# Two-layer modulated trunk: multi-scale attention, gated linear attention and gated feed-forward

A Trainium2 kernel in Tile, and a series of changes to it. Each change is traced through the code, then its result is given.

The kernel keeps the residual stream in `x_all` and runs layer 0 (eight head pairs of dilated, biased attention) and layer 1 (chunked gated linear attention), each followed by a gated feed-forward block. `split` loads a weight block into a `raw` slot and cuts it into `whi` and `wlo` tiles, and `mm3` adds three products of high and low parts in PSUM. Modulation vectors come from `ada_chunk`, which shares the `raw` slots and is traced between the other stages. PSUM is handed out as eight banks under tags `p`, `s` and `t` with 2, 3 and 3 slots. Tile derives the semaphores from the accesses and makes a tile wait when all slots of its tag are held, while `issue_after` and `behind` add only issue order.

## The inputs

The reference program's inputs, by name, type and shape:

~~~text
x: float32 [1, 256, 1024]
c: float32 [1, 1024]
w_in_a: float32 [1, 1024, 9216]
w_out_a: float32 [1, 1024, 1024]
rel_bias: float32 [32, 48]
w_in_b: float32 [1, 1024, 3088]
w_gate_b: float32 [1, 16, 512]
b_gate_b: float32 [1, 512]
gnorm_b: float32 [1, 256]
w_out_b: float32 [1, 1024, 1024]
norm_mix: float32 [2, 1024]
norm_ffn: float32 [2, 1024]
w_ada: float32 [2, 1024, 6144]
b_ada: float32 [2, 6144]
w_up: float32 [2, 1024, 5632]
conv_w: float32 [2, 3, 5632]
conv_b: float32 [2, 5632]
w_down: float32 [2, 2816, 1024]
norm_final: float32 [1024]
~~~

## The kernel

This version passes the check below.

~~~python
import math
from contextlib import ExitStack, contextmanager
import numpy as np
import concourse.bass as bass
import concourse.tile as tile
from concourse import mybir
from concourse.masks import make_identity
from concourse._compat import with_exitstack
F32 = mybir.dt.float32
EXP_LN = "natural_log_exp_and_others"
F32R = mybir.dt.float32r
U32 = mybir.dt.uint32
AF = mybir.ActivationFunctionType
ALU = mybir.AluOpType
P = 128
D = 1024
T = 256
KT = D // P
E = 64
NPAIR = 8
NG = 3
FF = 2816
NFF = FF // P
NH_B = 4
CH = 64
EPS = 1e-6
NEG = -1e30
CONFIGS = ((128, 1), (512, 4), (2048, 16))
N_BUCKETS = 32
MAX_DISTANCE = 2048
ROWS = ((0, 512), (2, 256), (1, 256))
NROW = 1024
BCOLS = 2 * P + T + 1
C_BADA = 0
C_NMIX = C_BADA + 96
C_NFFN = C_NMIX + 16
C_NFIN = C_NFFN + 16
C_CW = C_NFIN + 8
C_CB = C_CW + 2 * 3 * 44
C_BG = C_CB + 2 * 44
C_GN = C_BG + 4
C_END = C_GN + 2
ADA_ORDER = [x for kt in range(KT) for x in ((0, kt), (1, kt))]
ADA_ORDER += [(2, kt) for kt in range(KT)]
ADA_ORDER += [x for kt in range(KT) for x in ((3, kt), (4, kt))]
ADA_ORDER += [(5, kt) for kt in range(KT)]
@with_exitstack
def trunk(ctx: ExitStack, tc: tile.TileContext, I, out):
    nc = tc.nc
    PSUM = bass.MemoryType.PSUM
    const = ctx.enter_context(tc.tile_pool(name="const", bufs=1))
    state = ctx.enter_context(tc.tile_pool(name="state", bufs=1))
    wraw = ctx.enter_context(tc.tile_pool(name="wraw", bufs=4))
    wspl = ctx.enter_context(tc.tile_pool(name="wspl", bufs=3))
    tmp = ctx.enter_context(tc.tile_pool(name="tmp", bufs=3))
    psum = ctx.enter_context(tc.tile_pool(name="psum", bufs=2, space=PSUM))
    dram = ctx.enter_context(tc.tile_pool(name="dram", bufs=1, space=bass.MemoryType.DRAM))
    cycle = iter("pstpstst" * 1000)
    def bank(name="ps", tag=None):
        tag = tag or next(cycle)
        return psum.tile([P, 512], F32, tag=tag, name=name, bufs={"p": 2, "s": 3, "t": 3}[tag])
    mm = nc.tensor.matmul
    def exp_ln_after(last):
        with tc.issue_after(last.ins):
            nc.scalar.preload_act_table_set(EXP_LN)
    c_row = wspl.tile([P, 2048], F32, tag="whi", name="c_row")
    nc.sync.dma_start(c_row[:1, :D], I["c"])
    x_all = state.tile([P, KT, T], F32, name="x_all")
    x = [x_all[:, kt, :] for kt in range(KT)]
    for i in range(2):
        nc.sync.dma_start(x_all[:, 4 * i : 4 * i + 4, :], I["xT"][:, 4 * i : 4 * i + 4, :])
    small = const.tile([P, C_END], F32, name="small")
    nc.sync.dma_start(small, I["small"])
    def col(at):
        return small[:, at : at + 1]
    ones_row = const.tile([1, P], F32, name="ones_row")
    nc.vector.memset(ones_row, 1.0)
    ones_d = const.tile([P, P], F32, name="ones_d")
    nc.vector.memset(ones_d, 1.0 / D)
    ones_v = const.tile([P, P], F32, name="ones_v")
    nc.vector.memset(ones_v, 1.0 / 256)
    eps = const.tile([P, 1], F32, name="eps")
    nc.vector.memset(eps, EPS)
    ident = const.tile([P, P], F32, name="ident")
    make_identity(nc, ident)
    c_bc = const.tile([P, D], F32, name="c_bc")
    for n in range(2):
        ps = bank("cb", "t")
        mm(ps, ones_row, c_row[:1, 512 * n : 512 * n + 512], start=True, stop=True)
        silu = nc.scalar.activation(c_bc[:, 512 * n : 512 * n + 512], ps, AF.Silu)
    exp_ln_after(silu)
    mod = {}
    def ada_chunk(l, n, engines="vv"):
        raw = wraw.tile([P, 2048], F32, tag="raw", name="ada_raw")
        nc.sync.dma_start(raw, I["w_ada"][l, n])
        for s in range(2):
            piece, kt = ADA_ORDER[2 * n + s]
            dot = tmp.tile([P, 1], F32, tag="dot", name="dot", bufs=4)
            w = raw[:, D * s : D * s + D]
            if engines[s] == "v":
                nc.vector.tensor_tensor_reduce(
                    w, w, c_bc, op0=ALU.mult, op1=ALU.add, scale=1.0, scalar=0.0, accum_out=dot,
                )
            else:
                nc.gpsimd.tensor_tensor(w, w, c_bc, op=ALU.mult)
                nc.scalar.activation(w, w, AF.Identity, accum_out=dot)
            m = state.tile([P, 1], F32, tag=f"mod{l}{piece}{kt}", name="mod")
            b = col(C_BADA + 48 * l + 8 * piece + kt)
            if piece in (1, 4):
                g = col((C_NMIX if piece == 1 else C_NFFN) + 8 * l + kt)
                sc = tmp.tile([P, 1], F32, tag="sc", name="sc", bufs=4)
                nc.vector.tensor_scalar(sc, dot, b, 1.0, op0=ALU.add, op1=ALU.add)
                nc.vector.tensor_tensor(m, sc, g, op=ALU.mult)
            else:
                nc.vector.tensor_tensor(m, dot, b, op=ALU.add)
            mod[l, piece, kt] = m
    last_load = [None]
    def split(src, n, pool=True, dmas=1):
        raw = wraw.tile([P, 2048], F32, tag="raw", name="raw")
        for i in range(dmas):
            c = slice(n * i // dmas, n * (i + 1) // dmas)
            last_load[0] = nc.sync.dma_start(raw[:, c], src[:, c])
        hi = wspl.tile([P, 2048], F32R, tag="whi", name="whi")
        lo = wspl.tile([P, 2048], F32R, tag="wlo", name="wlo")
        for i in range(0, n, n // 2):
            c = slice(i, i + n // 2)
            nc.scalar.copy(hi[:, c], raw[:, c])
        cuts = [0, n // 2, n] if not pool else [0, 3 * n // 8, 3 * n // 4, n]
        for i, (a, b) in enumerate(zip(cuts, cuts[1:])):
            eng = nc.gpsimd if i == 2 else nc.vector
            eng.tensor_tensor(lo[:, a:b], raw[:, a:b], hi[:, a:b].bitcast(F32), op=ALU.subtract)
        return hi, lo
    def mm3(ps, a, b, start, stop):
        mm(ps, a[0], b[0], start=start, stop=False)
        mm(ps, a[0], b[1], start=False, stop=False)
        mm(ps, a[1], b[0], start=False, stop=stop)
    def hpart(name, dt, n=KT):
        return [state.tile([P, T], dt, tag=f"{name}{k}", name=name) for k in range(n)]
    def rstd_of(squares, ones, tag=None):
        ps = bank("ms", tag)
        for i, sq in enumerate(squares):
            mm(ps[:, :T], ones, sq, start=(i == 0), stop=(i == len(squares) - 1))
        ln = tmp.tile([P, T], F32, tag="ln", name="ln", bufs=2)
        nc.scalar.activation(ln, ps[:, :T], AF.Ln, bias=eps[:, 0:1])
        r = tmp.tile([P, T], F32, tag="rstd", name="rstd", bufs=2)
        nc.scalar.activation(r, ln, AF.Exp, scale=-0.5)
        return r
    sums = {}
    def add_square(kt):
        sq = tmp.tile([P, T], F32, tag="sq", name="sq")
        i = nc.scalar.activation(sq, x[kt], AF.Square)
        if kt in (0, KT - 1):
            sums[kt > 0] = sq
        else:
            acc = tmp.tile([P, T], F32, tag="sqacc", name="sqacc")
            (nc.gpsimd if kt < 6 else nc.vector).tensor_tensor(acc, sums[0], sq, op=ALU.add)
            sums[0] = acc
        if kt < 6:
            squared[0] = i
    h_hi, h_lo = hpart("hhi", F32R), hpart("hlo", F32R)
    def by_residue(ap):
        return ap.rearrange("p (i r) -> p r i", r=2)
    def in_order(ap):
        return ap.rearrange("p (r i) -> p i r", r=2)
    def grouped(ap):
        return ap.rearrange("p (r i) -> p r i", r=2)
    chain = {}
    squared = [None, None]
    @contextmanager
    def behind(*those):
        with ExitStack() as st:
            for i in those:
                st.enter_context(tc.issue_after(i.ins))
            yield
    def normed(l, sub, squares=None):
        r = rstd_of(squares or [sums[0], sums[1]], ones_d)
        for kt in range(KT):
            xr = tmp.tile([P, T], F32, tag="xr", name="xr")
            a, sh = mod[l, 3 * sub + 1, kt], mod[l, 3 * sub, kt]
            nc.vector.scalar_tensor_tensor(xr, x[kt], a[:, 0:1], r, op0=ALU.mult, op1=ALU.mult)
            src, hi, lo = xr[:, :], h_hi[kt][:, :], h_lo[kt][:, :]
            if (l, sub) == (0, 0):
                src, hi, lo = by_residue(src), grouped(hi), grouped(lo)
            i = nc.scalar.activation(hi, src, AF.Identity, bias=sh[:, 0:1])
            j = nc.vector.scalar_tensor_tensor(
                lo, src, sh[:, 0:1], hi.bitcast(F32), op0=ALU.add, op1=ALU.subtract
            )
            chain[kt] = i, j
        return [(h_hi[kt], h_lo[kt]) for kt in range(KT)]
    def residual(l, sub, kt, ps):
        g = mod[l, 3 * sub + 2, kt]
        i = nc.vector.scalar_tensor_tensor(x[kt], ps, g[:, 0:1], x[kt], op0=ALU.mult, op1=ALU.add)
        if kt < 6:
            squared[1] = i
    def parts(w, at, n=P):
        return w[0][:, at : at + n], w[1][:, at : at + n]
    tab = const.tile([33, 48], F32, name="tab")
    nc.sync.dma_start(tab[:32, :], I["rel_bias"])
    nc.vector.memset(tab[32:33, :], 1.0)
    oh = wspl.tile([P, 2048], F32, tag="whi", name="oh")
    nc.sync.dma_start(oh[:33, :NROW], I["onehot"])
    rows = wspl.tile([P, 2048], F32, tag="wlo", name="rows")
    rows_d = dram.tile([16, NROW], F32, name="rows_d")
    at_pool = tc.tile_pool(name="att", bufs=2)
    att = at_pool.__enter__()
    def load_bias(u):
        b = att.tile([P, 2, BCOLS], F32, tag="bias", name="bias")
        r = rows_d[:, :]
        for hh in range(2):
            at = r.offset + (2 * u + hh) * NROW
            src = bass.AP(r.tensor, at, [[2, P], [1, T + 1]])
            nc.sync.dma_start(b[:, hh, 2 * P :], src)
            src = bass.AP(r.tensor, at + 512, [[1, P], [256, 2], [1, P]])
            nc.sync.dma_start(b[:, hh, 0 : 2 * P].rearrange("p (g x) -> p g x", g=2), src)
        return b
    sq = att.tile([P, KT, T], F32, tag="bias", name="sq")
    nc.vector.tensor_tensor(sq[:, 0:4, :], x_all[:, 0:4, :], x_all[:, 0:4, :], op=ALU.mult)
    nc.scalar.activation(sq[:, 4:8, :], x_all[:, 4:8, :], AF.Square)
    for n in (4, 2, 1):
        nc.vector.tensor_tensor(sq[:, 0:n, :], sq[:, 0:n, :], sq[:, n : 2 * n, :], op=ALU.add)
    squares = [sq[:, 0, :]]
    at = 0
    for g, n in ROWS:
        ps = bank("rows", "s")
        c = slice(at, at + n)
        mm(ps[:16, :n], tab[:, 16 * g : 16 * g + 16], oh[:33, c], start=True, stop=True)
        nc.scalar.copy(rows[:16, c], ps[:16, :n])
        at += n
    w0 = []
    for kt in range(KT):
        ada_chunk(0, kt)
        w0.append(split(I["w0"][kt], 15 * P, dmas=2))
        if kt == 5:
            with tc.issue_after(last_load[0].ins):
                nc.sync.dma_start(rows_d, rows[:16, :NROW])
    h = normed(0, 0, squares=squares)
    o_hi, o_lo = [], []
    rest = [(0, n) for n in range(8, 24)] + [(1, n) for n in range(24)]
    def next_ada():
        if rest:
            ada_chunk(*rest.pop(0))
    def attend(u, q, k, v, bias):
        p_t = []
        for hh in range(2):
            e = slice(E * hh, E * hh + E)
            p = att.tile([P, 2, 512], F32, tag="prob", name="prob")
            m = tmp.tile([P, 8], F32, tag="m", name="m")
            b = bias[:, hh, :]
            for n in range(2):
                s = bank("s", "s")
                mm(s[:, 0:T], q[0][e, P * n : P * n + P], k[0][e, :], start=True, stop=True)
                for g in (1, 2):
                    c = slice(P * n, P * n + P)
                    mm(s[:, P * g + P : P * g + 2 * P], q[g][e, c], k[g][e, c], start=True, stop=True)
                first = BCOLS - 2 + n
                back = bass.AP(b.tensor, b.offset + first, [b.ap[0], [T - 1 - first, 2], [-1, T]])
                nc.vector.tensor_tensor_reduce(
                    p[:, n, :].rearrange("p (a b) -> p a b", a=2), s.rearrange("p (a b) -> p a b", a=2), back,
                    op0=ALU.add, op1=ALU.max, scale=1.0, scalar=-3e38, accum_out=m[:, n : n + 1],
                )
            nc.vector.tensor_scalar(m[:, 2:4], m[:, 0:2], -1.0, None, op0=ALU.mult)
            for n in range(2):
                nc.scalar.activation(p[:, n, :], p[:, n, :], AF.Exp, bias=m[:, 2 + n : 3 + n],
                                     accum_out=m[:, 4 + n : 5 + n])
            nc.vector.reciprocal(m[:, 6:8], m[:, 4:6])
            dg = att.tile([P, 2, P], F32, tag="dg", name="dg")
            for n in range(2):
                nc.vector.tensor_scalar(dg[:, n, :], ident, m[:, 6 + n : 7 + n], None, op0=ALU.mult)
            pt = att.tile([P, 2, 512], F32, tag="pt", name="pt")
            for n in range(2):
                t = bank("t", "t")
                for j in range(2):
                    keys = by_residue(p[:, j, 0:T])[:, n, :]
                    mm(t[:, P * j : P * j + P], keys, dg[:, j, :], start=True, stop=True)
                for g in (1, 2):
                    mm(t[:, P * g + P : P * g + 2 * P], p[:, n, P * g + P : P * g + 2 * P], dg[:, n, :],
                       start=True, stop=True)
                (nc.vector.tensor_copy if n else nc.scalar.copy)(pt[:, n, :], t)
            p_t.append(pt)
        po = bank("po", "t")
        for n in range(2):
            for hh in range(2):
                mm(po[E * hh : E * hh + E, :T], v[n][:, E * hh : E * hh + E], p_t[hh][:, n, 0:T],
                   start=(n == 0), stop=False)
        for n in range(2):
            for g in (1, 2):
                for hh in range(2):
                    mm(po[E * hh : E * hh + E, P * n : P * n + P],
                       v[n][:, P * g + E * hh : P * g + E * hh + E],
                       p_t[hh][:, n, P * g + P : P * g + 2 * P], start=False, stop=(n == 1 and g == 2))
        hi = att.tile([P, T], F32R, tag=f"ohi{u}", name="ohi", bufs=1)
        lo = att.tile([P, T], F32R, tag=f"olo{u}", name="olo", bufs=1)
        src, hv, lv = in_order(po[:, :T]), *(z.rearrange("p (i r) -> p i r", r=2) for z in (hi, lo))
        nc.scalar.copy(hv, src)
        nc.vector.tensor_tensor(lv, src, hv.bitcast(F32), op=ALU.subtract)
        o_hi.append(hi)
        o_lo.append(lo)
    def evacuate(q, k, g, pq, pk):
        nc.scalar.mul(q[g], pq, 0.125)
        if g == 0:
            nc.vector.tensor_copy(k[g].rearrange("p (i r) -> p i r", r=2), in_order(pk))
        else:
            nc.vector.tensor_copy(k[g], pk)
    for u in range(NPAIR):
        with tc.issue_after(last_load[0].ins):
            bias = load_bias(u)
        q = [att.tile([P, T], F32, tag=f"q{g}", name="q") for g in range(NG)]
        k = [att.tile([P, T], F32, tag=f"k{g}", name="k") for g in range(NG)]
        v = [att.tile([P, NG * P], F32, tag=f"v{t}", name="v") for t in range(2)]
        if u == 0:
            b0 = [bank("pqk", tg) for tg in "ssspp"]
            pqk = [b[:, T * i : T * i + T] for b in b0[:3] for i in range(2)]
            pv = b0[3:]
            b1 = [bank("pqk", "t") for _ in range(3)]
            pqk1 = [b[:, T * i : T * i + T] for b in b1 for i in range(2)]
            for kt in range(KT):
                s, e = kt == 0, kt == KT - 1
                for i in range(2 * NG):
                    mm3(pqk[i][:, :T], parts(w0[kt], P * i), h[kt], s and i % 2 == 0, e and i % 2 == 1)
                wv = parts(w0[kt], 6 * P, NG * P)
                for t in range(2):
                    ht = [y[:, P * t : P * t + P] for y in h[kt]]
                    mm3(pv[t][:, : NG * P], ht, wv, s, e)
                for i in range(2 * NG):
                    mm3(pqk1[i], parts(w0[kt], 9 * P + P * i), h[kt], s and i % 2 == 0, e and i % 2 == 1)
        if u < 2:
            for g in range(NG):
                evacuate(q, k, g, (pqk, pqk1)[u][2 * g], (pqk, pqk1)[u][2 * g + 1])
        else:
            for g in range(NG):
                w = split(I["wqk"][u - 2, g], 2048)
                pqk = bank("pqk", "p")
                pq, pk = pqk[:, :T], pqk[:, T:]
                for kt in range(KT):
                    s, e = kt == 0, kt == KT - 1
                    mm3(pq[:, :T], parts(w, 2 * P * kt), h[kt], s, False)
                    mm3(pk[:, :T], parts(w, 2 * P * kt + P), h[kt], False, e)
                evacuate(q, k, g, pq, pk)
        if u > 0:
            pv = [bank("pv", "p") for _ in range(2)]
            for half in range(2):
                w = split(I["wv"][u - 1, half], 1536)
                for k4 in range(4):
                    kt = 4 * half + k4
                    wv = parts(w, 384 * k4, 384)
                    for t in range(2):
                        ht = [y[:, P * t : P * t + P] for y in h[kt]]
                        mm3(pv[t][:, :384], ht, wv, kt == 0, kt == KT - 1)
        nc.scalar.copy(v[0], pv[0][:, :384])
        nc.vector.tensor_copy(v[1], pv[1][:, :384])
        attend(u, q, k, v, bias)
        if 0 < u < NPAIR - 1:
            for n in range(3):
                next_ada()
    o = list(zip(o_hi, o_lo))
    def project(src, o, l, sub):
        for n in range(4):
            w = split(src[n], 2048)
            ps = [bank("py", "ppst"[n])] * 2
            if n == 3:
                ps[1] = bank("py", "s")
            order = [(kt, i) for kt in range(KT) for i in range(2)]
            if n == 3:
                order.sort(key=lambda x: x[1])
            for kt, i in order:
                mm3(ps[i][:, T * i : T * i + T], parts(w, 2 * P * kt + P * i), o[kt],
                    kt == 0 and (n == 3 or i == 0), kt == KT - 1 and (n == 3 or i == 1))
            for i in range(2):
                residual(l, sub, 2 * n + i, ps[i][:, T * i : T * i + T])
                add_square(2 * n + i)
    project(I["w_out_a"], o, 0, 0)
    at_pool.__exit__(None, None, None)
    def ffn(l):
        h = normed(l, 1)
        with tc.tile_pool(name=f"ffn{l}", bufs=2) as pool:
            g_hi = [pool.tile([P, T], F32R, tag=f"ghi{i}", name="ghi", bufs=1) for i in range(NFF)]
            g_lo = [pool.tile([P, T], F32R, tag=f"glo{i}", name="glo", bufs=1) for i in range(NFF)]
            for i in range(NFF):
                with behind(*((), chain[3], chain[7])[min(i, 2)]):
                    w = split(I["w_up"][l, i], 2048)
                pab = bank("pab")
                pu = [pab[:, :T], pab[:, T:]]
                for kt in range(KT):
                    for s in range(2):
                        mm3(pu[s][:, :T], parts(w, 2 * P * kt + P * s), h[kt], kt == 0 and s == 0, kt == KT - 1 and s == 1)
                ab = []
                for s in range(2):
                    f = i + NFF * s
                    cw = [col(C_CW + 132 * l + 44 * j + f) for j in range(3)]
                    r = pool.tile([P, T], F32, tag=f"r{s}", name="r")
                    u = pu[s]
                    nc.scalar.activation(r, u[:, :T], AF.Identity, scale=cw[2], bias=col(C_CB + 44 * l + f))
                    nc.vector.scalar_tensor_tensor(r[:, 1:T], u[:, 0 : T - 1], cw[1], r[:, 1:T],
                                                   op0=ALU.mult, op1=ALU.add)
                    nc.vector.scalar_tensor_tensor(r[:, 2:T], u[:, 0 : T - 2], cw[0], r[:, 2:T],
                                                   op0=ALU.mult, op1=ALU.add)
                    ab.append(r)
                sa = pool.tile([P, T], F32, tag="sa", name="sa")
                silu = nc.scalar.activation(sa, ab[0], AF.Silu)
                g32 = pool.tile([P, T], F32, tag="g32", name="g32")
                nc.vector.tensor_tensor(g32, sa, ab[1], op=ALU.mult)
                nc.scalar.copy(g_hi[i], g32)
                nc.vector.tensor_tensor(g_lo[i], g32, g_hi[i].bitcast(F32), op=ALU.subtract)
                if i % (3, 5)[l] == 2 and i < 20:
                    with behind(*chain[7]):
                        next_ada()
            exp_ln_after(silu)
            for f2 in range(0, KT, 2):
                pd = [bank("pd") for _ in range(2)]
                for half, f in ((0, 0), (0, 1), (1, 0), (1, 1)):
                    w = split(I["w_down"][l, f2 + f, half], 11 * P)
                    for j in range(11):
                        i = 11 * half + j
                        mm3(pd[f][:, :T], parts(w, P * j), (g_hi[i], g_lo[i]), i == 0, i == NFF - 1)
                for f in range(2):
                    residual(l, 1, f2 + f, pd[f][:, :T])
                    add_square(f2 + f)
                    if l == 0 and f2 < 6:
                        next_ada()
    ffn(0)
    gl_pool = tc.tile_pool(name="gla", bufs=1)
    gla = gl_pool.__enter__()
    def gt(shape, name, dt=F32, bufs=1, tag=None):
        return gla.tile(shape, dt, tag=tag or name, name=name, bufs=bufs)
    nbg = gt([P, NH_B], "nbg")
    nc.vector.tensor_scalar(nbg, small[:, C_BG : C_BG + 4], -1.0, None, op0=ALU.mult)
    keep = gt([P, NH_B * T], "keep", tag="D")
    nc.gpsimd.memset(keep, 1.0)
    nc.gpsimd.memset(keep.rearrange("p (n c) -> p n c", c=CH)[:, :, 0:1], 0.0)
    h = normed(1, 0)
    causal = gt([P, P], "causal")
    nc.sync.dma_start(causal, I["causal"])
    with behind(*squared):
        w_gl = split(I["w_glr"], 7 * 16 + P)
    w_g = gt([16, 512], "w_g")
    nc.sync.dma_start(w_g, I["w_gate"])
    ps = bank("glr")
    for kt in range(KT):
        mm3(ps[:, :T], parts(w_gl, 16 * kt), h[kt], kt == 0, kt == KT - 1)
    glr = gt([16, T], "glr")
    glr_copy = nc.vector.tensor_copy(glr, ps[:16, :T])
    nz = gt([P, NH_B * T], "nz", tag="A")
    for hd in range(NH_B):
        ps = bank("z")
        mm(ps[:, :T], w_g[:, P * hd : P * hd + P], glr, start=True, stop=True)
        nc.scalar.activation(nz[:, T * hd : T * hd + T], ps[:, :T], AF.Identity,
                             scale=-1.0, bias=nbg[:, hd : hd + 1])
    ea = gt([P, NH_B * T], "ea", tag="B")
    nc.scalar.activation(ea, nz, AF.Abs)
    nc.scalar.activation(ea, ea, AF.Exp, scale=-1.0)
    nc.scalar.activation(ea, ea, AF.Ln, bias=1.0)
    sp = gt([P, NH_B * T], "sp", tag="C")
    nc.vector.scalar_tensor_tensor(sp, nz, 0.0, ea, op0=ALU.max, op1=ALU.add)
    cs = gt([P, NH_B * T], "cs")
    nc.vector.tensor_tensor_scan(cs, keep, sp, 0.0, op0=ALU.mult, op1=ALU.add)
    cs3 = cs.rearrange("p (n c) -> p n c", c=CH)
    last = cs3[:, :, CH - 1 : CH]
    e_q, e_k, e_d = (gt([P, NH_B * T], n, tag=t) for n, t in (("e_q", "A"), ("e_k", "B"), ("e_d", "D")))
    nc.scalar.activation(e_q, cs, AF.Exp, scale=-1.0 / 16)
    nc.scalar.activation(e_k, cs, AF.Exp, scale=1.0 / 16)
    dl = gt([P, NH_B * T], "dl", tag="C")
    nc.vector.tensor_tensor(dl.rearrange("p (n c) -> p n c", c=CH), cs3,
                            last.to_broadcast([P, NH_B * 4, CH]), op=ALU.subtract)
    nc.scalar.activation(e_d, dl, AF.Exp, scale=1.0 / 16)
    dec = gt([P, NH_B * 4], "dec")
    nc.scalar.activation(dec, last.rearrange("p n c -> p (n c)"), AF.Exp, scale=-1.0 / 16)
    pv = [[bank("pv", tg) for _ in range(2)] for tg in "ps"]
    for n in range(4):
        with behind(*((chain[7][0], glr_copy) if n else squared)):
            w = split(I["w_v_b"][n], 2048)
            if n:
                next_ada()
        for i in range(2):
            kt = 2 * n + i
            for t in range(2):
                ht = [y[:, P * t : P * t + P] for y in h[kt]]
                for s in range(2):
                    mm3(pv[t][s], ht, parts(w, D * i + 512 * s, 512), kt == 0, kt == KT - 1)
    v = [gt([P, D], f"v{t}") for t in range(2)]
    for t in range(2):
        nc.scalar.copy(v[t][:, 0:512], pv[t][0])
        nc.vector.tensor_copy(v[t][:, 512:D], pv[t][1])
    s_r = []
    for n in range(4):
        w = split(I["w_r_b"][n], 2048)
        pr = bank("pr")
        for kt in range(KT):
            for s in range(2):
                mm3(pr[:, T * s : T * s + T], parts(w, 2 * P * kt + P * s), h[kt],
                    kt == 0 and s == 0, kt == KT - 1 and s == 1)
        r = gt([P, 2, T], f"sr{n}")
        next_ada()
        silu = nc.scalar.activation(r, pr.rearrange("p (a b) -> p a b", a=2), AF.Silu)
        for et in range(2):
            nc.gpsimd.tensor_scalar(r[:, et, :], r[:, et, :], col(C_GN + et), None, op0=ALU.mult)
        s_r.append(r)
    exp_ln_after(silu)
    o = []
    for hd in range(NH_B):
        w = split(I["w_qk_b"][hd], 2048)
        pqk = bank("pqk", "p")
        pq, pk = pqk[:, :T], pqk[:, T:]
        for kt in range(KT):
            mm3(pq, parts(w, 2 * P * kt), h[kt], kt == 0, False)
            mm3(pk, parts(w, 2 * P * kt + P), h[kt], False, kt == KT - 1)
        c = slice(T * hd, T * hd + T)
        q_t, k_t, k_d = (gt([P, T], nm, bufs=2) for nm in ("q_t", "k_t", "k_d"))
        nc.vector.scalar_tensor_tensor(q_t, pq, P ** -0.5, e_q[:, c], op0=ALU.mult, op1=ALU.mult)
        nc.vector.tensor_tensor(k_t, pk, e_k[:, c], op=ALU.mult)
        nc.vector.tensor_tensor(k_d, pk, e_d[:, c], op=ALU.mult)
        a_t = []
        ps = bank("a", "s")
        for t in range(2):
            c = slice(P * t, P * t + P)
            mm(ps[:, c], k_t[:, c], q_t[:, c], start=True, stop=True)
            a = gt([P, P], f"a{t}", bufs=2)
            nc.gpsimd.memset(a, 0.0)
            nc.vector.copy_predicated(a, causal.bitcast(U32), ps[:, c])
            a_t.append(a)
        ps = bank("kdt", "t")
        kd = gt([P, T], "kdT", bufs=2)
        for t in range(2):
            c = slice(P * t, P * t + P)
            nc.tensor.transpose(ps[:, c], k_d[:, c], ident)
        nc.vector.tensor_copy(kd, ps[:, :T])
        vh = slice(T * hd, T * hd + T)
        st = []
        for n in range(3):
            t, r = n // 2, slice(CH * (n % 2), CH * (n % 2) + CH)
            ps = bank("kv", "stt"[n])
            mm(ps[:, :T], kd[r, P * t : P * t + P], v[t][r, vh], start=True, stop=True)
            s = gt([P, T], f"st{n}")
            if n == 0:
                nc.vector.tensor_copy(s, ps[:, :T])
            else:
                nc.vector.scalar_tensor_tensor(s, st[-1], dec[:, 4 * hd + n : 4 * hd + n + 1], ps[:, :T],
                                               op0=ALU.mult, op1=ALU.add)
            st.append(s)
        po = bank("o", "s")
        for et in range(2):
            ev = slice(T * hd + P * et, T * hd + P * et + P)
            for t in range(2):
                d = po[:, T * et + P * t : T * et + P * t + P]
                mm(d, v[t][:, ev], a_t[t], start=True, stop=False)
                for n in range(2 * t, 2 * t + 2):
                    if n:
                        mm(po[:, T * et + CH * n : T * et + CH * n + CH],
                           st[n - 1][:, P * et : P * et + P], q_t[:, CH * n : CH * n + CH],
                           start=False, stop=(n % 2 == 1))
        sq = gt([P, 2 * T], "osq", bufs=2)
        nc.scalar.activation(sq, po, AF.Square)
        acc = gt([P, T], "oacc", bufs=2)
        nc.vector.tensor_tensor(acc, sq[:, 0:T], sq[:, T : 2 * T], op=ALU.add)
        og = gt([P, 2, T], "og", bufs=2)
        nc.vector.tensor_tensor(og, po.rearrange("p (a b) -> p a b", a=2), s_r[hd], op=ALU.mult)
        rr = rstd_of([acc], ones_v, "t")
        for et in range(2):
            i = 2 * hd + et
            on = og[:, et, :]
            nc.vector.tensor_tensor(on, on, rr, op=ALU.mult)
            hi, lo = gt([P, T], f"ohi{i}", F32R), gt([P, T], f"olo{i}", F32R)
            nc.scalar.copy(hi, on)
            nc.vector.tensor_tensor(lo, on, hi.bitcast(F32), op=ALU.subtract)
            o.append((hi, lo))
    project(I["w_out_b"], o, 1, 0)
    gl_pool.__exit__(None, None, None)
    ffn(1)
    with tc.tile_pool(name="fin", bufs=1) as pool:
        y = pool.tile([P, KT, T], F32, name="y")
        xg = pool.tile([P, KT - 1, T], F32, name="xg")
        for kt in range(KT - 1):
            nc.gpsimd.tensor_scalar(xg[:, kt, :], x[kt], col(C_NFIN + kt), None, op0=ALU.mult)
        r = rstd_of([sums[0], sums[1]], ones_d)
        for kt in range(3):
            nc.gpsimd.tensor_tensor(y[:, kt, :], xg[:, kt, :], r, op=ALU.mult)
        for kt in range(3, KT - 1):
            nc.vector.tensor_tensor(y[:, kt, :], xg[:, kt, :], r, op=ALU.mult)
        nc.vector.scalar_tensor_tensor(y[:, 7, :], x[7], col(C_NFIN + 7), r, op0=ALU.mult, op1=ALU.mult)
        for eng, a, b in ((nc.sync, 3, 6), (nc.scalar, 0, 3), (nc.sync, 6, 8)):
            eng.dma_start(out[a:b].rearrange("k p t -> p k t"), y[:, a:b, :])
def _bias_onehot():
    oh = np.zeros((33, NROW), np.float32)
    exact = N_BUCKETS // 2
    at = 0
    for g, size in ROWS:
        window, dilation = CONFIGS[g]
        dist = np.arange(512) - 255 if g == 0 else 2 * (np.arange(256) - 127)
        n = np.maximum(dist, exact).astype(np.float32)
        large = exact + (
            np.log(n / np.float32(exact)) / np.float32(math.log(MAX_DISTANCE / exact)) * np.float32(N_BUCKETS - exact)
        ).astype(np.int32)
        bucket = np.where(dist < exact, dist, np.minimum(large, N_BUCKETS - 1))
        ok = (dist >= 0) & (dist <= window) & (dist % dilation == 0) & (dist < T)
        for j in range(size):
            oh[bucket[j] if ok[j] else 32, at + j] = 1.0 if ok[j] else NEG
        at += size
    return oh
def _laid_out(a):
    A = {}
    def vec(v):
        return v.reshape(-1, P).T
    A["c"] = a["c"]
    A["small"] = np.concatenate(
        [vec(a[n]) for n in ("b_ada", "norm_mix", "norm_ffn", "norm_final", "conv_w", "conv_b", "b_gate_b", "gnorm_b")],
        axis=1,
    )
    A["xT"] = a["x"][0].T.reshape(KT, P, T).transpose(1, 0, 2)
    wa = a["w_ada"].reshape(2, D, 6, KT, P)
    wa = np.stack([wa[:, :, p, k, :] for p, k in ADA_ORDER], axis=1)
    A["w_ada"] = wa.reshape(2, 24, 2, D, P).transpose(0, 1, 4, 2, 3).reshape(2, 24, P, 2 * D)
    A["rel_bias"] = a["rel_bias"]
    A["onehot"] = _bias_onehot()
    w = a["w_in_a"][0].reshape(KT, P, NG, 3, NPAIR, P)
    qk = w[:, :, :, 0:2]
    A["w0"] = np.concatenate(
        [
            qk[:, :, :, :, 0].reshape(KT, P, 6 * P),
            w[:, :, :, 2, 0].reshape(KT, P, 3 * P),
            qk[:, :, :, :, 1].reshape(KT, P, 6 * P),
        ],
        axis=2,
    )
    A["wqk"] = qk[:, :, :, :, 2:].transpose(4, 2, 1, 0, 3, 5).reshape(6, NG, P, 2048)
    A["wv"] = w[:, :, :, 2, 1:].reshape(2, 4, P, NG, 7, P).transpose(4, 0, 2, 1, 3, 5).reshape(7, 2, P, 1536)
    def pairs(w):
        n = w.shape[1] // 256
        return w.reshape(KT, P, n, 256).transpose(2, 1, 0, 3).reshape(n, P, 2048)
    A["w_out_a"] = pairs(a["w_out_a"][0])
    A["w_out_b"] = pairs(a["w_out_b"][0])
    wu = a["w_up"].reshape(2, KT, P, 2, NFF, P)
    A["w_up"] = wu.transpose(0, 4, 2, 1, 3, 5).reshape(2, NFF, P, 2048)
    wd = a["w_down"].reshape(2, 2, 11, P, KT, P)
    A["w_down"] = wd.transpose(0, 4, 1, 3, 2, 5).reshape(2, KT, 2, P, 11 * P)
    wb = a["w_in_b"][0]
    A["w_qk_b"] = wb[:, 0:1024].reshape(KT, P, 2, NH_B, P).transpose(3, 1, 0, 2, 4).reshape(NH_B, P, 2048)
    A["w_v_b"] = wb[:, 1024:2048].reshape(4, 2, P, D).transpose(0, 2, 1, 3).reshape(4, P, 2 * D)
    A["w_glr"] = wb[:, 2048:2064].reshape(KT, P, 16).transpose(1, 0, 2).reshape(P, KT * 16)
    A["w_glr"] = np.pad(A["w_glr"], ((0, 0), (0, P - 16)))
    A["w_r_b"] = pairs(wb[:, 2064:])
    A["w_gate"] = a["w_gate_b"][0]
    s, t = np.arange(P)[:, None], np.arange(P)[None, :]
    A["causal"] = ((s // CH == t // CH) & (s <= t)).astype(np.float32)
    return {k: np.ascontiguousarray(v) for k, v in A.items()}
def build(arrays):
    import concourse.bacc as bacc
    nc = bacc.Bacc("TRN2", target_bir_lowering=False, num_devices=1)
    I = {
        k: nc.dram_tensor(f"in_{k}", v.shape, mybir.dt.from_np(v.dtype), kind="ExternalInput").ap()
        for k, v in arrays.items()
    }
    out = nc.dram_tensor("out_y", (KT, P, T), F32, kind="ExternalOutput").ap()
    with tile.TileContext(nc, schedule_with_timeline_sim=True) as tc:
        trunk(tc, I, out)
    return nc
def kernel(**inputs):
    from concourse.bass_utils import run_bass_kernel_spmd
    arrays = _laid_out({k: np.asarray(v) for k, v in inputs.items()})
    nc = build(arrays)
    r = run_bass_kernel_spmd(nc, [{f"in_{k}": v for k, v in arrays.items()}], core_ids=[0])
    y = r.results[0]["out_y"]
    return np.ascontiguousarray(y.reshape(D, T).T.reshape(1, T, D))
~~~

## The check

Each version is built for the chip and then run in the instruction-level simulator with its race detector on. The run must end, and the outputs must be finite and agree with the reference within bounds. A version can fail by a data race (a PSUM bank conflict among them), a semaphore race, a deadlock, NaN or inf, wrong values, a read of memory that it has not written, or a refusal by the build. The simulator fills memory that was never written with NaN and refuses most reads of bytes that still belong to an earlier tile. Tile gives a tile its slot at its first write; tiles of one tag take their slots in the order in which the code first writes them, while other ready work may be reordered; a deadlock over slots is found when the kernel is built.

## Change 1, to the kernel above

~~~diff
--- before.py
+++ after.py
@@ -136,14 +136,15 @@
         mm(ps, a[1], b[0], start=False, stop=stop)
     def hpart(name, dt, n=KT):
         return [state.tile([P, T], dt, tag=f"{name}{k}", name=name) for k in range(n)]
+    norm_ops = []
     def rstd_of(squares, ones, tag=None):
         ps = bank("ms", tag)
         for i, sq in enumerate(squares):
-            mm(ps[:, :T], ones, sq, start=(i == 0), stop=(i == len(squares) - 1))
+            a = mm(ps[:, :T], ones, sq, start=(i == 0), stop=(i == len(squares) - 1))
         ln = tmp.tile([P, T], F32, tag="ln", name="ln", bufs=2)
         nc.scalar.activation(ln, ps[:, :T], AF.Ln, bias=eps[:, 0:1])
         r = tmp.tile([P, T], F32, tag="rstd", name="rstd", bufs=2)
-        nc.scalar.activation(r, ln, AF.Exp, scale=-0.5)
+        norm_ops[:] = a, nc.scalar.activation(r, ln, AF.Exp, scale=-0.5)
         return r
     sums = {}
     def add_square(kt):
@@ -199,10 +200,10 @@
     nc.vector.memset(tab[32:33, :], 1.0)
     oh = wspl.tile([P, 2048], F32, tag="whi", name="oh")
     nc.sync.dma_start(oh[:33, :NROW], I["onehot"])
-    rows = wspl.tile([P, 2048], F32, tag="wlo", name="rows")
     rows_d = dram.tile([16, NROW], F32, name="rows_d")
     at_pool = tc.tile_pool(name="att", bufs=2)
     att = at_pool.__enter__()
+    rows = att.tile([16, NROW], F32, tag="prob", name="rows")
     def load_bias(u):
         b = att.tile([P, 2, BCOLS], F32, tag="bias", name="bias")
         r = rows_d[:, :]
@@ -219,21 +220,21 @@
     for n in (4, 2, 1):
         nc.vector.tensor_tensor(sq[:, 0:n, :], sq[:, 0:n, :], sq[:, n : 2 * n, :], op=ALU.add)
     squares = [sq[:, 0, :]]
-    at = 0
-    for g, n in ROWS:
-        ps = bank("rows", "s")
-        c = slice(at, at + n)
-        mm(ps[:16, :n], tab[:, 16 * g : 16 * g + 16], oh[:33, c], start=True, stop=True)
-        nc.scalar.copy(rows[:16, c], ps[:16, :n])
-        at += n
     w0 = []
     for kt in range(KT):
         ada_chunk(0, kt)
-        w0.append(split(I["w0"][kt], 15 * P, dmas=2))
-        if kt == 5:
-            with tc.issue_after(last_load[0].ins):
-                nc.sync.dma_start(rows_d, rows[:16, :NROW])
+        w0.append(split(I["w0"][kt], 15 * P, dmas=1 if kt else 2))
     h = normed(0, 0, squares=squares)
+    with behind(*norm_ops):
+        at = 0
+        for g, n in ROWS:
+            ps = bank("rows", "s")
+            c = slice(at, at + n)
+            mm(ps[:16, :n], tab[:, 16 * g : 16 * g + 16], oh[:33, c], start=True, stop=True)
+            nc.scalar.copy(rows[:, c], ps[:16, :n])
+            at += n
+    with tc.issue_after(last_load[0].ins):
+        nc.sync.dma_start(rows_d, rows)
     o_hi, o_lo = [], []
     rest = [(0, n) for n in range(8, 24)] + [(1, n) for n in range(24)]
     def next_ada():
@@ -415,6 +416,8 @@
                 for f in range(2):
                     residual(l, 1, f2 + f, pd[f][:, :T])
                     add_square(f2 + f)
+                    if l == 1 and f2 + f < KT - 1:
+                        nc.scalar.mul(x[f2 + f], x[f2 + f], col(C_NFIN + f2 + f))
                     if l == 0 and f2 < 6:
                         next_ada()
     ffn(0)
@@ -565,19 +568,14 @@
     project(I["w_out_b"], o, 1, 0)
     gl_pool.__exit__(None, None, None)
     ffn(1)
-    with tc.tile_pool(name="fin", bufs=1) as pool:
-        y = pool.tile([P, KT, T], F32, name="y")
-        xg = pool.tile([P, KT - 1, T], F32, name="xg")
-        for kt in range(KT - 1):
-            nc.gpsimd.tensor_scalar(xg[:, kt, :], x[kt], col(C_NFIN + kt), None, op0=ALU.mult)
-        r = rstd_of([sums[0], sums[1]], ones_d)
-        for kt in range(3):
-            nc.gpsimd.tensor_tensor(y[:, kt, :], xg[:, kt, :], r, op=ALU.mult)
-        for kt in range(3, KT - 1):
-            nc.vector.tensor_tensor(y[:, kt, :], xg[:, kt, :], r, op=ALU.mult)
-        nc.vector.scalar_tensor_tensor(y[:, 7, :], x[7], col(C_NFIN + 7), r, op0=ALU.mult, op1=ALU.mult)
-        for eng, a, b in ((nc.sync, 3, 6), (nc.scalar, 0, 3), (nc.sync, 6, 8)):
-            eng.dma_start(out[a:b].rearrange("k p t -> p k t"), y[:, a:b, :])
+    r = rstd_of([sums[0], sums[1]], ones_d)
+    for kt in range(2):
+        nc.gpsimd.tensor_tensor(x[kt], x[kt], r, op=ALU.mult)
+    for kt in range(2, KT - 1):
+        nc.vector.tensor_tensor(x[kt], x[kt], r, op=ALU.mult)
+    nc.vector.scalar_tensor_tensor(x[7], x[7], col(C_NFIN + 7), r, op0=ALU.mult, op1=ALU.mult)
+    for eng, a, b in ((nc.sync, 2, 5), (nc.scalar, 0, 2), (nc.sync, 5, 8)):
+        eng.dma_start(out[a:b].rearrange("k p t -> p k t"), x_all[:, a:b, :])
 def _bias_onehot():
     oh = np.zeros((33, NROW), np.float32)
     exact = N_BUCKETS // 2
~~~

The change puts `rows` under tag `prob`, builds it after `normed`, and replaces the final `y` and `xg` with in-place scaling of `x`. Two things are to be checked: whether `oh` gives up its `whi` slot without waiting on a `w0` split that needs that slot, and whether every read of the unscaled `x[kt]` comes before the `C_NFIN` scaling.

Tag `whi` has 3 slots, first written by `c_row`, `oh`, then eight `hi` tiles. `c_row` leaves after the two `cb` matmuls. The readers of `oh` are the three `rows` matmuls, which read `tab` and take the three empty `s` banks. `behind(*norm_ops)` puts them after the mean-square matmul, which reads `ones_d` and `sq`, made from `x_all`. No `w0` split is involved, so `oh` leaves.

The copies follow the `Exp` and write `rows`, the first tile of tag `prob`: 4096 bytes, the size of `p`, with 2 slots. They free the `s` banks for the `u == 0` matmuls, which release the `w0` tiles in turn.

In `ffn(1)`, `normed(1, 1)` has already read `x`. Then `residual` writes `x[kt]`, `add_square` squares it, and only then `nc.scalar.mul` scales it; Tile keeps that write behind the read. Slices 0 to 6 are scaled there once, and `x[7]` once in the last product. `r` comes from `sums`, so no later line reads an unscaled slice that was overwritten.

Verdict: it passes the check.

Result: the version passed the check.

## Change 2, on top of change 1

This one passes the check and is taken as given; a later change starts from it.

~~~diff
--- before.py
+++ after.py
@@ -200,6 +200,7 @@
     nc.vector.memset(tab[32:33, :], 1.0)
     oh = wspl.tile([P, 2048], F32, tag="whi", name="oh")
     nc.sync.dma_start(oh[:33, :NROW], I["onehot"])
+    rows = wspl.tile([P, 2048], F32, tag="wlo", name="rows")
     rows_d = dram.tile([16, NROW], F32, name="rows_d")
     at_pool = tc.tile_pool(name="att", bufs=2)
     att = at_pool.__enter__()
@@ -231,10 +232,10 @@
             ps = bank("rows", "s")
             c = slice(at, at + n)
             mm(ps[:16, :n], tab[:, 16 * g : 16 * g + 16], oh[:33, c], start=True, stop=True)
-            nc.scalar.copy(rows[:, c], ps[:16, :n])
+            nc.scalar.copy(rows[:16, c], ps[:16, :n])
             at += n
     with tc.issue_after(last_load[0].ins):
-        nc.sync.dma_start(rows_d, rows)
+        nc.sync.dma_start(rows_d, rows[:16, :NROW])
     o_hi, o_lo = [], []
     rest = [(0, n) for n in range(8, 24)] + [(1, n) for n in range(24)]
     def next_ada():
~~~

## Change 3, to the kernel above

~~~diff
--- before.py
+++ after.py
@@ -200,7 +200,15 @@
     oh = wspl.tile([P, 2048], F32, tag="whi", name="oh")
     nc.sync.dma_start(oh[:33, :NROW], I["onehot"])
     rows = wspl.tile([P, 2048], F32, tag="wlo", name="rows")
+    at = 0
+    for g, n in ROWS:
+        ps = bank("rows", "s")
+        c = slice(at, at + n)
+        mm(ps[:16, :n], tab[:, 16 * g : 16 * g + 16], oh[:33, c], start=True, stop=True)
+        nc.vector.tensor_copy(rows[:16, c], ps[:16, :n])
+        at += n
     rows_d = dram.tile([16, NROW], F32, name="rows_d")
+    nc.sync.dma_start(rows_d, rows[:16, :NROW])
     at_pool = tc.tile_pool(name="att", bufs=2)
     att = at_pool.__enter__()
     def load_bias(u):
@@ -213,26 +221,18 @@
             src = bass.AP(r.tensor, at + 512, [[1, P], [256, 2], [1, P]])
             nc.sync.dma_start(b[:, hh, 0 : 2 * P].rearrange("p (g x) -> p g x", g=2), src)
         return b
-    sq = att.tile([P, KT, T], F32, tag="bias", name="sq")
-    nc.vector.tensor_tensor(sq[:, 0:4, :], x_all[:, 0:4, :], x_all[:, 0:4, :], op=ALU.mult)
-    nc.scalar.activation(sq[:, 4:8, :], x_all[:, 4:8, :], AF.Square)
-    for n in (4, 2, 1):
-        nc.vector.tensor_tensor(sq[:, 0:n, :], sq[:, 0:n, :], sq[:, n : 2 * n, :], op=ALU.add)
-    squares = [sq[:, 0, :]]
-    at = 0
-    for g, n in ROWS:
-        ps = bank("rows", "s")
-        c = slice(at, at + n)
-        mm(ps[:16, :n], tab[:, 16 * g : 16 * g + 16], oh[:33, c], start=True, stop=True)
-        nc.scalar.copy(rows[:16, c], ps[:16, :n])
-        at += n
+    squares = []
+    for kt in range(KT):
+        sq = att.tile([P, T], F32, tag=f"ohi{kt}", name="sq", bufs=1)
+        if kt % 2:
+            nc.vector.tensor_tensor(sq, x[kt], x[kt], op=ALU.mult)
+        else:
+            nc.scalar.activation(sq, x[kt], AF.Square)
+        squares.append(sq)
     w0 = []
     for kt in range(KT):
-        ada_chunk(0, kt)
-        w0.append(split(I["w0"][kt], 15 * P, dmas=2))
-        if kt == 5:
-            with tc.issue_after(last_load[0].ins):
-                nc.sync.dma_start(rows_d, rows[:16, :NROW])
+        ada_chunk(0, kt, "pv")
+        w0.append(split(I["w0"][kt], 15 * P, pool=False))
     h = normed(0, 0, squares=squares)
     o_hi, o_lo = [], []
     rest = [(0, n) for n in range(8, 24)] + [(1, n) for n in range(24)]
@@ -430,15 +430,14 @@
     h = normed(1, 0)
     causal = gt([P, P], "causal")
     nc.sync.dma_start(causal, I["causal"])
-    with behind(*squared):
-        w_gl = split(I["w_glr"], 7 * 16 + P)
+    w_gl = split(I["w_glr"], 7 * 16 + P)
     w_g = gt([16, 512], "w_g")
     nc.sync.dma_start(w_g, I["w_gate"])
     ps = bank("glr")
     for kt in range(KT):
         mm3(ps[:, :T], parts(w_gl, 16 * kt), h[kt], kt == 0, kt == KT - 1)
     glr = gt([16, T], "glr")
-    glr_copy = nc.vector.tensor_copy(glr, ps[:16, :T])
+    nc.vector.tensor_copy(glr, ps[:16, :T])
     nz = gt([P, NH_B * T], "nz", tag="A")
     for hd in range(NH_B):
         ps = bank("z")
@@ -466,10 +465,9 @@
     nc.scalar.activation(dec, last.rearrange("p n c -> p (n c)"), AF.Exp, scale=-1.0 / 16)
     pv = [[bank("pv", tg) for _ in range(2)] for tg in "ps"]
     for n in range(4):
-        with behind(*((chain[7][0], glr_copy) if n else squared)):
-            w = split(I["w_v_b"][n], 2048)
-            if n:
-                next_ada()
+        w = split(I["w_v_b"][n], 2048)
+        if n:
+            next_ada()
         for i in range(2):
             kt = 2 * n + i
             for t in range(2):
@@ -491,8 +489,6 @@
         r = gt([P, 2, T], f"sr{n}")
         next_ada()
         silu = nc.scalar.activation(r, pr.rearrange("p (a b) -> p a b", a=2), AF.Silu)
-        for et in range(2):
-            nc.gpsimd.tensor_scalar(r[:, et, :], r[:, et, :], col(C_GN + et), None, op0=ALU.mult)
         s_r.append(r)
     exp_ln_after(silu)
     o = []
@@ -551,13 +547,13 @@
         nc.scalar.activation(sq, po, AF.Square)
         acc = gt([P, T], "oacc", bufs=2)
         nc.vector.tensor_tensor(acc, sq[:, 0:T], sq[:, T : 2 * T], op=ALU.add)
-        og = gt([P, 2, T], "og", bufs=2)
-        nc.vector.tensor_tensor(og, po.rearrange("p (a b) -> p a b", a=2), s_r[hd], op=ALU.mult)
         rr = rstd_of([acc], ones_v, "t")
         for et in range(2):
             i = 2 * hd + et
-            on = og[:, et, :]
-            nc.vector.tensor_tensor(on, on, rr, op=ALU.mult)
+            on = gt([P, T], "on", bufs=2)
+            nc.vector.scalar_tensor_tensor(on, po[:, T * et : T * et + T], col(C_GN + et), rr,
+                                           op0=ALU.mult, op1=ALU.mult)
+            nc.vector.tensor_tensor(on, on, s_r[hd][:, et, :], op=ALU.mult)
             hi, lo = gt([P, T], f"ohi{i}", F32R), gt([P, T], f"olo{i}", F32R)
             nc.scalar.copy(hi, on)
             nc.vector.tensor_tensor(lo, on, hi.bitcast(F32), op=ALU.subtract)
@@ -567,16 +563,15 @@
     ffn(1)
     with tc.tile_pool(name="fin", bufs=1) as pool:
         y = pool.tile([P, KT, T], F32, name="y")
-        xg = pool.tile([P, KT - 1, T], F32, name="xg")
-        for kt in range(KT - 1):
+        xg = pool.tile([P, 2, T], F32, name="xg")
+        for kt in range(2):
             nc.gpsimd.tensor_scalar(xg[:, kt, :], x[kt], col(C_NFIN + kt), None, op0=ALU.mult)
         r = rstd_of([sums[0], sums[1]], ones_d)
-        for kt in range(3):
+        for kt in range(2):
             nc.gpsimd.tensor_tensor(y[:, kt, :], xg[:, kt, :], r, op=ALU.mult)
-        for kt in range(3, KT - 1):
-            nc.vector.tensor_tensor(y[:, kt, :], xg[:, kt, :], r, op=ALU.mult)
-        nc.vector.scalar_tensor_tensor(y[:, 7, :], x[7], col(C_NFIN + 7), r, op0=ALU.mult, op1=ALU.mult)
-        for eng, a, b in ((nc.sync, 3, 6), (nc.scalar, 0, 3), (nc.sync, 6, 8)):
+        for kt in range(2, KT):
+            nc.vector.scalar_tensor_tensor(y[:, kt, :], x[kt], col(C_NFIN + kt), r, op0=ALU.mult, op1=ALU.mult)
+        for eng, a, b in ((nc.sync, 2, 5), (nc.scalar, 0, 2), (nc.sync, 5, 8)):
             eng.dma_start(out[a:b].rearrange("k p t -> p k t"), y[:, a:b, :])
 def _bias_onehot():
     oh = np.zeros((33, NROW), np.float32)
@@ -649,7 +644,7 @@
         for k, v in arrays.items()
     }
     out = nc.dram_tensor("out_y", (KT, P, T), F32, kind="ExternalOutput").ap()
-    with tile.TileContext(nc, schedule_with_timeline_sim=True) as tc:
+    with tile.TileContext(nc) as tc:
         trunk(tc, I, out)
     return nc
 def kernel(**inputs):
~~~

The change fills `rows_d` early, squares `x` into eight tiles, moves the `C_GN` scaling to `on`, drops several ordering edges and the timeline scheduling option, and reworks the final scaling. Two things are to be checked: whether the `ohi` slots holding `squares` are released before `attend` writes them, and whether `po` keeps its bank until both `on` products have read it.

Each `sq` is `[P, T]`, 1 KiB, under `f"ohi{kt}"` with `bufs=1`, filled from `x[kt]`. Its only reader is one of the eight matmuls in `rstd_of`, called by `normed(0, 0, squares=squares)`; they need `ones_d` and a `p` bank, nothing from `attend`. `attend(u)` first writes that tag in `nc.scalar.copy(hv, src)`, also 1 KiB. Its `po` descends from `q`, `k` and `v`, these from `h`, and `h` from the `r` those matmuls produce. The slot is therefore free by then.

Tag `s` has 3 banks; a head takes them for `a`, the first `kv` and `po`. `po` is read by the `Square` and by both runs of `nc.vector.scalar_tensor_tensor(on, ...)`, and its slot is released after all three. `rstd_of([acc], ones_v, "t")` takes a `t` bank, so waiting for `rr` needs no `s` bank.

`C_GN` left `s_r` and enters `on` once. In `gla`, `og` frees 4 KiB and `on` takes 2 KiB. `rows_d` is filled before any `load_bias`, and each output is multiplied by `C_NFIN` once.

Verdict: it passes the check.

Result: the version passed the check.

## Change 4, on top of change 1

~~~diff
--- before.py
+++ after.py
@@ -559,8 +559,10 @@
         rr = rstd_of([acc], ones_v, "t")
         for et in range(2):
             i = 2 * hd + et
-            on = og[:, et, :]
-            nc.vector.tensor_tensor(on, on, rr, op=ALU.mult)
+            on = gt([P, T], "on", bufs=2)
+            nc.vector.scalar_tensor_tensor(on, po[:, T * et : T * et + T], col(C_GN + et), rr,
+                                           op0=ALU.mult, op1=ALU.mult)
+            nc.vector.tensor_tensor(on, on, s_r[hd][:, et, :], op=ALU.mult)
             hi, lo = gt([P, T], f"ohi{i}", F32R), gt([P, T], f"olo{i}", F32R)
             nc.scalar.copy(hi, on)
             nc.vector.tensor_tensor(lo, on, hi.bitcast(F32), op=ALU.subtract)
@@ -568,14 +570,18 @@
     project(I["w_out_b"], o, 1, 0)
     gl_pool.__exit__(None, None, None)
     ffn(1)
-    r = rstd_of([sums[0], sums[1]], ones_d)
-    for kt in range(2):
-        nc.gpsimd.tensor_tensor(x[kt], x[kt], r, op=ALU.mult)
-    for kt in range(2, KT - 1):
-        nc.vector.tensor_tensor(x[kt], x[kt], r, op=ALU.mult)
-    nc.vector.scalar_tensor_tensor(x[7], x[7], col(C_NFIN + 7), r, op0=ALU.mult, op1=ALU.mult)
-    for eng, a, b in ((nc.sync, 2, 5), (nc.scalar, 0, 2), (nc.sync, 5, 8)):
-        eng.dma_start(out[a:b].rearrange("k p t -> p k t"), x_all[:, a:b, :])
+    with tc.tile_pool(name="fin", bufs=1) as pool:
+        y = pool.tile([P, KT, T], F32, name="y")
+        xg = pool.tile([P, 2, T], F32, name="xg")
+        for kt in range(2):
+            nc.gpsimd.tensor_scalar(xg[:, kt, :], x[kt], col(C_NFIN + kt), None, op0=ALU.mult)
+        r = rstd_of([sums[0], sums[1]], ones_d)
+        for kt in range(2):
+            nc.gpsimd.tensor_tensor(y[:, kt, :], xg[:, kt, :], r, op=ALU.mult)
+        for kt in range(2, KT):
+            nc.vector.scalar_tensor_tensor(y[:, kt, :], x[kt], col(C_NFIN + kt), r, op0=ALU.mult, op1=ALU.mult)
+        for eng, a, b in ((nc.sync, 2, 5), (nc.scalar, 0, 2), (nc.sync, 5, 8)):
+            eng.dma_start(out[a:b].rearrange("k p t -> p k t"), y[:, a:b, :])
 def _bias_onehot():
     oh = np.zeros((33, NROW), np.float32)
     exact = N_BUCKETS // 2
@@ -647,7 +653,7 @@
         for k, v in arrays.items()
     }
     out = nc.dram_tensor("out_y", (KT, P, T), F32, kind="ExternalOutput").ap()
-    with tile.TileContext(nc, schedule_with_timeline_sim=True) as tc:
+    with tile.TileContext(nc) as tc:
         trunk(tc, I, out)
     return nc
 def kernel(**inputs):
~~~

The change computes `on` from `po`, `col(C_GN + et)`, `rr` and `s_r`, restores a final stage with `y` and `xg`, and drops the timeline scheduling option. Two things are to be checked: whether the `C_NFIN` weight enters each output exactly once across `ffn(1)` and the final stage, and whether the `C_GN` weight enters each `on` exactly once across `s_r` and the new product.

`ffn(1)` still runs `nc.scalar.mul(x[f2 + f], x[f2 + f], col(C_NFIN + f2 + f))` for slices 0 to 6, and the final stage multiplies by `col(C_NFIN + kt)` again. `s_r` is still multiplied by `col(C_GN + et)`, and `on` multiplies by it again. Both weights enter twice, which is wrong, but only a program that runs can show it.

The build meets `gla` first. `og` is still allocated, and `on` adds a tag of 2 × 1,024 bytes. Per partition: tags A to D and `cs` 20,480; `v` 8,192; `sr` 8,192; `ohi` and `olo` 16,384; `q_t`, `k_t`, `k_d` 6,144; `osq` and `og` 8,192; `oacc`, `kdT`, `a` 6,144; `st` 3,072; `w_g`, `glr`, `causal` 3,584; `nbg` and `dec` 96; `on` 2,048. The sum is 82,528.

Still open are `const` 8,352, `state` 27,648, `wraw` 32,768, `wspl` 49,152 and `tmp` 13,664: 131,584 bytes. The Trainium skill's "SBUF — State Buffer" page gives about 208 KiB usable, about 212,800 bytes. That leaves about 81,200, so `gla` cannot be placed.

Verdict: the build refuses it.

Result: the version was refused by the build.

~~~text
ValueError: Not enough space for pool "gla" with 80.59375 kb per partition, max_allocated=0 in MemoryType.SB. There was 79.34375 kb per partition left
  Pool allocated at kernel.py:425
  line 662, in kernel: nc = build(arrays)
  line 657, in build: trunk(tc, I, out)
~~~

## Change 5, on top of change 3

~~~diff
--- before.py
+++ after.py
@@ -1,5 +1,5 @@
 import math
-from contextlib import ExitStack, contextmanager
+from contextlib import ExitStack
 import numpy as np
 import concourse.bass as bass
 import concourse.tile as tile
@@ -114,12 +114,9 @@
             else:
                 nc.vector.tensor_tensor(m, dot, b, op=ALU.add)
             mod[l, piece, kt] = m
-    last_load = [None]
-    def split(src, n, pool=True, dmas=1):
+    def split(src, n, pool=True):
         raw = wraw.tile([P, 2048], F32, tag="raw", name="raw")
-        for i in range(dmas):
-            c = slice(n * i // dmas, n * (i + 1) // dmas)
-            last_load[0] = nc.sync.dma_start(raw[:, c], src[:, c])
+        nc.sync.dma_start(raw[:, :n], src)
         hi = wspl.tile([P, 2048], F32R, tag="whi", name="whi")
         lo = wspl.tile([P, 2048], F32R, tag="wlo", name="wlo")
         for i in range(0, n, n // 2):
@@ -148,15 +145,13 @@
     sums = {}
     def add_square(kt):
         sq = tmp.tile([P, T], F32, tag="sq", name="sq")
-        i = nc.scalar.activation(sq, x[kt], AF.Square)
+        nc.scalar.activation(sq, x[kt], AF.Square)
         if kt in (0, KT - 1):
             sums[kt > 0] = sq
         else:
             acc = tmp.tile([P, T], F32, tag="sqacc", name="sqacc")
-            (nc.gpsimd if kt < 6 else nc.vector).tensor_tensor(acc, sums[0], sq, op=ALU.add)
+            nc.vector.tensor_tensor(acc, sums[0], sq, op=ALU.add)
             sums[0] = acc
-        if kt < 6:
-            squared[0] = i
     h_hi, h_lo = hpart("hhi", F32R), hpart("hlo", F32R)
     def by_residue(ap):
         return ap.rearrange("p (i r) -> p r i", r=2)
@@ -164,14 +159,6 @@
         return ap.rearrange("p (r i) -> p i r", r=2)
     def grouped(ap):
         return ap.rearrange("p (r i) -> p r i", r=2)
-    chain = {}
-    squared = [None, None]
-    @contextmanager
-    def behind(*those):
-        with ExitStack() as st:
-            for i in those:
-                st.enter_context(tc.issue_after(i.ins))
-            yield
     def normed(l, sub, squares=None):
         r = rstd_of(squares or [sums[0], sums[1]], ones_d)
         for kt in range(KT):
@@ -181,17 +168,14 @@
             src, hi, lo = xr[:, :], h_hi[kt][:, :], h_lo[kt][:, :]
             if (l, sub) == (0, 0):
                 src, hi, lo = by_residue(src), grouped(hi), grouped(lo)
-            i = nc.scalar.activation(hi, src, AF.Identity, bias=sh[:, 0:1])
-            j = nc.vector.scalar_tensor_tensor(
+            nc.scalar.activation(hi, src, AF.Identity, bias=sh[:, 0:1])
+            nc.vector.scalar_tensor_tensor(
                 lo, src, sh[:, 0:1], hi.bitcast(F32), op0=ALU.add, op1=ALU.subtract
             )
-            chain[kt] = i, j
         return [(h_hi[kt], h_lo[kt]) for kt in range(KT)]
     def residual(l, sub, kt, ps):
         g = mod[l, 3 * sub + 2, kt]
-        i = nc.vector.scalar_tensor_tensor(x[kt], ps, g[:, 0:1], x[kt], op0=ALU.mult, op1=ALU.add)
-        if kt < 6:
-            squared[1] = i
+        nc.vector.scalar_tensor_tensor(x[kt], ps, g[:, 0:1], x[kt], op0=ALU.mult, op1=ALU.add)
     def parts(w, at, n=P):
         return w[0][:, at : at + n], w[1][:, at : at + n]
     tab = const.tile([33, 48], F32, name="tab")
@@ -208,7 +192,6 @@
         nc.vector.tensor_copy(rows[:16, c], ps[:16, :n])
         at += n
     rows_d = dram.tile([16, NROW], F32, name="rows_d")
-    nc.sync.dma_start(rows_d, rows[:16, :NROW])
     at_pool = tc.tile_pool(name="att", bufs=2)
     att = at_pool.__enter__()
     def load_bias(u):
@@ -302,8 +285,7 @@
         else:
             nc.vector.tensor_copy(k[g], pk)
     for u in range(NPAIR):
-        with tc.issue_after(last_load[0].ins):
-            bias = load_bias(u)
+        bias = load_bias(u)
         q = [att.tile([P, T], F32, tag=f"q{g}", name="q") for g in range(NG)]
         k = [att.tile([P, T], F32, tag=f"k{g}", name="k") for g in range(NG)]
         v = [att.tile([P, NG * P], F32, tag=f"v{t}", name="v") for t in range(2)]
@@ -356,17 +338,15 @@
     def project(src, o, l, sub):
         for n in range(4):
             w = split(src[n], 2048)
-            ps = [bank("py", "ppst"[n])] * 2
-            if n == 3:
-                ps[1] = bank("py", "s")
+            ps = bank("py", "ppst"[n])
             order = [(kt, i) for kt in range(KT) for i in range(2)]
             if n == 3:
                 order.sort(key=lambda x: x[1])
             for kt, i in order:
-                mm3(ps[i][:, T * i : T * i + T], parts(w, 2 * P * kt + P * i), o[kt],
-                    kt == 0 and (n == 3 or i == 0), kt == KT - 1 and (n == 3 or i == 1))
+                mm3(ps[:, T * i : T * i + T], parts(w, 2 * P * kt + P * i), o[kt],
+                    (kt, i) == order[0], (kt, i) == order[-1])
             for i in range(2):
-                residual(l, sub, 2 * n + i, ps[i][:, T * i : T * i + T])
+                residual(l, sub, 2 * n + i, ps[:, T * i : T * i + T])
                 add_square(2 * n + i)
     project(I["w_out_a"], o, 0, 0)
     at_pool.__exit__(None, None, None)
@@ -376,8 +356,7 @@
             g_hi = [pool.tile([P, T], F32R, tag=f"ghi{i}", name="ghi", bufs=1) for i in range(NFF)]
             g_lo = [pool.tile([P, T], F32R, tag=f"glo{i}", name="glo", bufs=1) for i in range(NFF)]
             for i in range(NFF):
-                with behind(*((), chain[3], chain[7])[min(i, 2)]):
-                    w = split(I["w_up"][l, i], 2048)
+                w = split(I["w_up"][l, i], 2048)
                 pab = bank("pab")
                 pu = [pab[:, :T], pab[:, T:]]
                 for kt in range(KT):
@@ -402,8 +381,7 @@
                 nc.scalar.copy(g_hi[i], g32)
                 nc.vector.tensor_tensor(g_lo[i], g32, g_hi[i].bitcast(F32), op=ALU.subtract)
                 if i % (3, 5)[l] == 2 and i < 20:
-                    with behind(*chain[7]):
-                        next_ada()
+                    next_ada()
             exp_ln_after(silu)
             for f2 in range(0, KT, 2):
                 pd = [bank("pd") for _ in range(2)]
~~~

The change removes `behind`, `chain`, `squared`, `last_load` and the DMA from `rows` to `rows_d`, moves the `add_square` sums to the Vector engine, and gives each `project` step one bank. Two things are to be checked: whether both halves of the shared `ps` bank start clean under one `start` flag, and whether `rows_d` is written before `load_bias` reads it.

In `project`, both halves of `ps` share one bank, and only the first matmul of `order` carries `start`. Its output covers 128 partitions, so all four quadrants. The Trainium skill's "PSUM — Partial Sum Buffer" page says that such a matmul clears the written-bits of the whole bank on those quadrants, and that a later matmul overwrites where the bit is clear. The half i = 1 starts on clear bits, also at n = 3, where `order` runs all of i = 0 first. This place holds.

`rows_d` is a DRAM tile of 16 × 1024. In the version it starts from, `nc.sync.dma_start(rows_d, rows[:16, :NROW])` is its one writer, placed right after the tile is made; the diff deletes that line. The three `nc.vector.tensor_copy(rows[:16, c], ps[:16, :n])` still fill `rows`, but nothing carries it to DRAM.

`load_bias(0)` then reads `rows_d` through `[[2, P], [1, T + 1]]`, 128 × 257 elements, into `b`. None was ever written, so all of them are NaN. No dependency can order this read, because no write exists.

Verdict: it produces NaN or inf.

Result: the version produced NaN or inf.

~~~text
NonfiniteError: rows_d_134 has 32896 nan elements, 100%
~~~

## Change 6, on top of change 2

~~~diff
--- before.py
+++ after.py
@@ -204,7 +204,6 @@
     rows_d = dram.tile([16, NROW], F32, name="rows_d")
     at_pool = tc.tile_pool(name="att", bufs=2)
     att = at_pool.__enter__()
-    rows = att.tile([16, NROW], F32, tag="prob", name="rows")
     def load_bias(u):
         b = att.tile([P, 2, BCOLS], F32, tag="bias", name="bias")
         r = rows_d[:, :]
~~~

The change deletes the `att.tile` assignment, so `rows` is the `wspl` tile of tag `wlo`, still filled after the `w0` splits. Two things are to be checked: whether `oh` frees its `whi` slot for the `w0` splits, and whether `rows` can take a `wlo` slot without waiting on `w0` matmuls that need the `s` banks its copies read.

`oh` holds one of 3 `whi` slots. Its readers, the three `rows` matmuls, need `tab`, three free `s` banks and the mean-square matmul they stand behind; none needs `w0`. They run, `oh` and `c_row` leave, and splits 0 to 2 of `w0` take all three `whi` and all three `wlo` slots.

The three `rows` matmuls now hold all three `s` banks until `nc.scalar.copy(rows[:16, c], ps[:16, :n])` reads them. That copy is the first write of `rows`, tag `wlo`. The code writes it after the eight `w0` splits, so `rows` is ninth in that tag after eight `lo` tiles and gets its slot only once `w0[7]` has one.

`w0[3]` needs slots that `w0[0]` holds. `w0[0]` is released by the `u == 0` matmuls at kt = 0. Those include the `pqk` tiles of `"ssspp"`, three of tag `s`, which follow the `rows` banks in that tag and find 0 of 3 free. The circle is closed: `s` banks wait on `rows`, `rows` on `w0[7]`, that on `w0[3]`, and `w0[3]` on the `s` banks.

Verdict: it deadlocks.

Result: the version deadlocked.

~~~text
DeadlockException: Deadlock detected!
Tile pqk_365 (needed by I-373, InstMatmult from kernel.py::134) is waiting for a slot of tag 's' of pool 'psum' (bufs=3); all of that tag's slots are held by rows_342, rows_345, rows_348.
Tile whi_213 (needed by I-215, InstTensorCopy from kernel.py::127) is waiting for a slot of tag 'whi' (without tag= or offset=, a tile's tag is its name) of pool 'wspl' (bufs=3); all of that tag's slots are held by whi_150, whi_171, whi_192.
Tile ada_raw_283 (needed by I-284, InstDMACopy from kernel.py::95) is waiting for a slot of tag 'raw' of pool 'wraw' (bufs=4); all of that tag's slots are held by raw_211, raw_232, raw_253, raw_274.
If the tiles on a line above must be live at the same time, raise bufs= for their tag or give some of them another tag.
  line 656, in kernel: nc = build(arrays)
[cut]
~~~
